# A change to a kernel

A Trainium2 kernel in raw Bass. Each change is traced through the code before it is run; then its result is given, and at the end why.

## The inputs

From the reference program:

~~~python
D_MODEL = 1024
BATCH = 1
SEQ = 512
DEPTH = 2
CHUNK = 64
EPS = 1e-6
ROPE_THETA = 10000.0
MASK_VALUE = -1e30
A_HEADS = 8
A_KV_HEADS = 2
A_HEAD_DIM = 64
A_WIDTH = A_HEADS * A_HEAD_DIM
A_KV_WIDTH = A_KV_HEADS * A_HEAD_DIM
WINDOW = 128
WINDOW_CHUNKS = WINDOW // CHUNK
B_GROUPS = 8
B_GROUP_DIM = 64
B_WIDTH = B_GROUPS * B_GROUP_DIM
B_BLOCK = 128
C_HEADS = 4
C_KEY_DIM = 128
C_VAL_DIM = 128
C_WIDTH = C_HEADS * C_KEY_DIM
N_BRANCH = 3
BRANCH_WIDTH = 512
IN_SIZES = (A_WIDTH, A_KV_WIDTH, A_KV_WIDTH, A_WIDTH,
            B_WIDTH, B_WIDTH, B_WIDTH,
            C_WIDTH, C_WIDTH, C_WIDTH, C_WIDTH,
            N_BRANCH * D_MODEL)
IN_WIDTH = sum(IN_SIZES)
SPLIT_IDX = tuple(int(i) for i in np.cumsum(IN_SIZES)[:-1])
kernel_name = "hybrid_swa_gmlp_hgrn2_block"
_drawn_inputs = setup_inputs
def setup_inputs(seed: int = 0) -> dict:
    key = jax.random.key(seed)
    ks = jax.random.split(key, 16)
    f32 = jnp.float32
    x = jax.random.normal(ks[0], (BATCH, SEQ, D_MODEL), f32)
    offsets = jax.random.randint(ks[1], (BATCH, 1), 0, 1024, dtype=jnp.int32)
    positions = (offsets + jnp.arange(SEQ, dtype=jnp.int32)[None, :]).astype(jnp.int32)
    w_in = jax.random.normal(ks[2], (DEPTH, D_MODEL, IN_WIDTH), f32) * D_MODEL ** -0.5
    b_merge = jax.random.normal(ks[3], (DEPTH, N_BRANCH, D_MODEL), f32) * 0.1
    w_branch = jax.random.normal(ks[4], (DEPTH, N_BRANCH, BRANCH_WIDTH, D_MODEL), f32) * BRANCH_WIDTH ** -0.5
    w_out = jax.random.normal(ks[5], (DEPTH, D_MODEL, D_MODEL), f32) * (0.5 * D_MODEL ** -0.5)
    norm_g = 1.0 + 0.05 * jax.random.normal(ks[6], (DEPTH, D_MODEL), f32)
    final_g = 1.0 + 0.05 * jax.random.normal(ks[7], (D_MODEL,), f32)
    attn_sinks = 0.5 * jax.random.normal(ks[8], (DEPTH, A_HEADS), f32)
    sp_w = jax.random.normal(ks[9], (DEPTH, B_GROUPS, B_BLOCK, B_BLOCK), f32) * (0.5 * B_BLOCK ** -0.5)
    sp_b = 1.0 + 0.1 * jax.random.normal(ks[10], (DEPTH, B_GROUPS, B_BLOCK), f32)
    sp_ln_g = 1.0 + 0.05 * jax.random.normal(ks[11], (DEPTH, B_WIDTH), f32)
    sp_ln_b = 0.05 * jax.random.normal(ks[12], (DEPTH, B_WIDTH), f32)
    hgrn_lb = jax.random.normal(ks[13], (DEPTH, C_WIDTH), f32)
    hgrn_norm_g = 1.0 + 0.05 * jax.random.normal(ks[14], (DEPTH, C_WIDTH), f32)
    return {"x": x, "positions": positions, "w_in": w_in, "b_merge": b_merge,
            "w_branch": w_branch, "w_out": w_out, "norm_g": norm_g, "final_g": final_g,
            "attn_sinks": attn_sinks, "sp_w": sp_w, "sp_b": sp_b, "sp_ln_g": sp_ln_g,
            "sp_ln_b": sp_ln_b, "hgrn_lb": hgrn_lb, "hgrn_norm_g": hgrn_norm_g}
def setup_inputs(seed=0):
    import zlib
    import numpy as np
    out = dict(_drawn_inputs(seed))
    spreads = {}
    factors = {'b_merge': 5.188,
     'attn_sinks': 62.35,
     'sp_b': 3.819,
     'sp_ln_g': 21.896,
     'sp_ln_b': 22.33,
     'hgrn_norm_g': 5.009}
    for name, (base, spread) in spreads.items():
        noise = np.random.default_rng([zlib.crc32(name.encode()), seed]).standard_normal(out[name].shape)
        drawn = base * np.exp(spread * noise) if base else spread * noise
        out[name] = __import__('jax').numpy.asarray(drawn.astype(out[name].dtype))
    for name, factor in factors.items():
        out[name] = (out[name] * factor).astype(out[name].dtype)
    return out
~~~

## The kernel

This version passes the check below. Parts that the changes do not touch are left out, as marked.

~~~python
from contextlib import ExitStack
import numpy as np
import concourse.bass as bass
from concourse import mybir
DEPTH, T, D = 2, 512, 1024
P = 128
KT = D // P
TB = T // P
A_HEADS, HD = 8, 64
EPS = 1e-6
ROPE_THETA = 10000.0
MASK_VALUE = -1e30
AQ, AK, AV, AG, BU, BV, BG, CQ, CF, CI, CG, MG = (
    int(v) for v in np.cumsum([0, 512, 128, 128, 512, 512, 512, 512, 512, 512, 512, 512]))
UC = 256
KB = 1024
UNITS = ([("q", 0), ("q", 1), ("k", 0), ("v", 0)]
         + [(k, p) for p in range(2) for k in ("cf", "cq", "ci")]
         + [("bv", 0), ("bv", 1), ("ag", 0), ("ag", 1), ("bu", 0), ("bu", 1)]
         + [("bg", 0), ("bg", 1), ("cg", 0), ("cg", 1)]
         + [(k, p * 3 + n) for p in range(4) for n in range(3) for k in ("merge", "mix")]
         + [("out", o) for o in range(4)])
NU = len(UNITS)
JOBS = [(u, t) for u in range(NU) for t in range(1 if UNITS[u][0] in ("k", "v") else 2)]
NJ = len(JOBS)
KIND = [UNITS[u][0] for u, _ in JOBS]
FIRST = {UNITS[u]: n for n, (u, t) in enumerate(JOBS) if t == 0}
JOBS_TO = [max(n for n, (v, _) in enumerate(JOBS) if v == u) + 1 for u in range(NU)]
BY_VECTOR = ("cf", "cq", "ag", "bu", "bg", "cg", "merge", "mix", "out")
EVAC_NO = []
# ... lines 31 to 33 left out
SG_JOBS = [n for n in range(NJ) if KIND[n] in ("ag", "bu", "bg", "cg")]
GATE_JOBS = [n for n in SG_JOBS if KIND[n] != "bu"]
BRANCH = {"ag": 0, "bg": 1, "cg": 2}
LEVELS = 7
DIAG = (12, 25)
PAIRS = ((0,), (1, 2), (3, 4), (5, 6))
ATTN = 7
LATE = {0: 2, 1: 2, 3: 4, 4: 5}
ROPE_AT = (2, 3, 3, 4, 5)
E_POOL, E_VEC, E_OUT = (3, 7), (0, 1, 2, 4, 5, 6), (0, 1, 2, 3, 4, 5, 7, 6)
NJP = 3
WB, RB = 2, 3
assert NU % WB == 0 and NU % RB == 0
def constants():
    c = np.zeros((P, P + 8 * LEVELS + 8), np.float32)
# ... lines 49 to 56 left out
    o = P + 8 * LEVELS
    freq = np.float32(ROPE_THETA) ** (-np.arange(0, HD, 2, dtype=np.float32) / np.float32(HD))
    c[:, o] = np.tile(freq, P // (HD // 2))
    c[:, o + 1] = np.where(np.arange(P) % HD < HD // 2, -2.0, 2.0)
    return c
def build(nc, x, positions, w_in, b_merge, w_branch, w_out, norm_g, final_g, attn_sinks, sp_w, sp_b,
          sp_ln_g, sp_ln_b, hgrn_lb, hgrn_norm_g, consts, out):
    f32, f32r, i32 = mybir.dt.float32, mybir.dt.float32r, mybir.dt.int32
    ALU = mybir.AluOpType
    ACT = mybir.ActivationFunctionType
    AX = mybir.AxisListType.X
    SCALE = HD ** -0.5
    NC_ = consts.shape[1]
    ctx = ExitStack()
    with ctx:
        base = [-(-nc.sbuf_base // 32) * 32]
        def region(kib):
            at = base[0]
            base[0] += int(kib * KB)
            return at
        def at(name, shape, offset, dt=f32):
            return nc.alloc_sbuf_tensor_at(name, shape, dt, offset=offset)
        XT = at("xT", [P, KT, T], region(16))
        HH = at("h_hi", [P, KT, T], r_hh := region(16), f32r)
        HL = at("h_lo", [P, KT, T], region(16), f32r)
        r_raw = region(8 * RB)
        RAW = at("w_raw", [P, RB, KT * UC], r_raw)
        WLO = at("w_lo", [P, RB, KT * UC], r_raw, f32r)
        WHI = at("w_hi", [P, WB, KT * UC], region(8 * WB), f32r)
        r_brh, r_brl = region(24), region(24)
        BRH = at("branch_hi", [P, 3, 4, T], r_brh, f32r)
        BRL = at("branch_lo", [P, 3, 4, T], r_brl, f32r)
        OX = at("branch_out", [P, 3, 4, T], r_brh)
        r_ob, r_oc3 = r_brh + 8 * KB, r_brh + 22 * KB
        SPW = at("sp_w_rows", [P, 8, P], r_ob)
        LNG = at("ln_g", [P, T], r_ob + 4 * KB)
        LNB = at("ln_b", [P, T], r_ob + 6 * KB)
        SPB = at("sp_b_rows", [P, 4, P], r_oc3)
        PR = at("probs", [P, 2, TB, P], r_brl)
        VF = at("v_a_features", [P, T], r_brl)
        VA = at("v_a", [P, TB, P], r_brl + 4 * KB)
        KP = at("k_rot", [P, T], r_brl + 6 * KB)
        BC = [at(f"decay_cum{p}", [P, 2, T], r_brl + (8 + 8 * p) * KB) for p in range(2)]
        KK = [at(f"key_c{p}", [P, 2, T], r_brl + (12 + 8 * p) * KB) for p in range(2)]
        r_scr = region(40)
        YH = at("y_hi", [P, KT, T], r_scr, f32r)
        YL = at("y_lo", [P, KT, T], r_scr + 16 * KB, f32r)
        GM = at("merge_gate", [P, 2, 2, T], r_scr + 32 * KB)
        XTOK = at("x_tokens", [P, TB, D], r_scr)
        QP = at("q_rot", [P, 4, T], r_scr)
        GV = at("gelu_v", [P, TB, T], r_scr)
        PT = at("probsT", [P, 2, T], r_scr + 8 * KB)
        WT = at("sp_wT", [P, 8, P], r_scr + 8 * KB)
        QC = [at(f"query_c{p}", [P, 2, T], r_scr + (12 + 4 * p) * KB) for p in range(2)]
        VC = at("v_c", [P, TB, T], r_scr + 20 * KB)
        XL = [at(f"level_ops{b}", [P, 2 * T], r_scr + (28 + 4 * b) * KB) for b in range(2)]
        KHT = at("k_hatT", [P, 2, 3, P], r_scr + 36 * KB)
        VB = at("v_a_even", [P, TB, P], r_scr + 36 * KB)
        E = [at(f"decay{b}", [P, 2 * T], region(4)) for b in range(2)]
        SS = at("sum_sq", [P, T], base[0] - 2 * KB)
        QS = at("q_halves_swapped", [P, 3, T], base[0] - 8 * KB)
        r_at = region(4)
        AT = at("attnT", [P, 2, T], r_at)
        R1 = at("rope_cos", [P, T], r_at)
        R2 = at("rope_sin", [P, T], r_at + 2 * KB)
        TP = at("product", [P, 2, T], r_at)
        ST = at("state", [P, 2, 3, P], region(3))
        r_sg = region(4)
        SG = at("gate", [P, 2, T], r_sg)
        QR = at("q_raw", [P, 3, T], r_sg)
        TT = at("full", [P, 2, T], r_tt := region(4))
        KS = at("k_groups_swapped", [P, T], r_tt + 2 * KB)
        CST = at("consts", [P, NC_], region(NC_ * 4 / KB))
        ONE = at("ones", [P, P], region(0.5))
        RS = at("rstd", [P, T], region(2))
        COS = at("cos", [P, T], region(2))
        SIN = at("sin", [P, T], region(2))
        base[0] = -(-base[0] // 32) * 32
        small = at("small", [P, 260], region(1040 / KB))
        assert DEPTH == 2
        assert base[0] <= nc.sbuf_usable_end, (base[0], nc.sbuf_usable_end)
        VL = small[:, 0:96].rearrange("p (l c) -> p l c", l=2)
        VC48 = small[:, 96:144]
        SK, NSK = small[:, 152:160], small[:, 160:168]
        MX, NM, SM, ES, DN, RD = (small[:, 168 + 8 * c:176 + 8 * c].rearrange("p (h t) -> p h t", h=2)
                                  for c in range(6))
        BS = small[:, 216:240].rearrange("p (b s) -> p b s", b=4)
        MV = small[:, 240:248].rearrange("p (b s) -> p b s", b=4)
        RL = small[:, 248:252]
        EP = small[:, 252:253]
        PIH = small[:, 253:254]
        RT = small[:, 254:258]
        VR = at("vec_rows", [96, P], r_brl)
        LBT = at("lb_work", [P, 64], r_brl + 1 * KB)
        POSI = at("pos_int", [P, T], r_brh, i32)
        ANG = at("angle", [P, T], r_brh + 2 * KB)
        TRN = at("turns", [P, T], r_brh + 4 * KB)
        SH = at("sin_half", [P, T], r_brh + 6 * KB)
        CH = at("cos_half", [P, T], r_brh + 8 * KB)
        OUT = at("out_tokens", [P, TB, D], r_hh)
        FGB = at("final_g_rows", [P, D], r_hh + 16 * KB)
        ID = CST[:, 0:P]
        FREQ, SIGN2 = (CST[:, P + 8 * LEVELS + c:P + 8 * LEVELS + c + 1] for c in (0, 1))
        def mask(lev):
            return CST[:, P + 8 * lev:P + 8 * (lev + 1)].bitcast(mybir.dt.uint8)
        ng = VC48[:, 0:8]
        bm = VC48[:, 8:32]
        hng, lb, oml, noml = (VC48[:, c:c + 4] for c in (32, 36, 40, 44))
        PJ = [ctx.enter_context(nc.psum_tensor(f"pj{b}", [P, T], f32)) for b in range(NJP)]
        M = [ctx.enter_context(nc.psum_tensor(f"mx{b}", [P, T], f32)) for b in range(5)]
        def sem(name):
            return ctx.enter_context(nc.semaphore(name))
        layer_sems = []
        def lsem(name):
            layer_sems.append(sem(name))
            return layer_sems[-1]
        layer_done = lsem("layer_done")
        raw_in = [lsem(f"raw_in{b}") for b in range(RB)]
        side_in = lsem("side_in")
        w_hi, w_lo, w_lo_vec = lsem("w_hi"), lsem("w_lo"), lsem("w_lo_vec")
        pj_done = lsem("pj_done")
        act_evac, vec_evac = lsem("act_evac"), lsem("vec_evac")
        norm_sum, rstd_ready = lsem("norm_sum"), lsem("rstd_ready")
        vT_done, va_ready = lsem("vT_done"), lsem("va_ready")
        clamped, vb_ready, sg_ready, gm_ready = (
            lsem(n) for n in ("clamped", "vb_ready", "sg_ready", "gm_ready"))
        vec_step, act_step, pool_step = lsem("vec_step"), lsem("act_step"), lsem("pool_step")
        vecs_ready = lsem("vecs_ready")
        rope_done, k_swapped = lsem("rope_done"), lsem("k_swapped")
        scores_done, negmax_ready, exp_done = lsem("scores_done"), lsem("negmax_ready"), lsem("exp_done")
        probs_ready, pT_done, pT_evac, pv_done = lsem("probs_ready"), lsem("pT_done"), lsem("pT_evac"), lsem("pv_done")
        oa_evac, first_zero = lsem("oa_evac"), lsem("first_zero")
        sig_ready, logf_ready = lsem("sig_ready"), lsem("logf_ready")
        c_keys = lsem("c_keys")
        diff_done, decay_ready, ops_ready = lsem("diff_done"), lsem("decay_ready"), lsem("ops_ready")
        lev_done, at_evac = lsem("lev_done"), lsem("at_evac")
        khat_ready, khT_done, khT_evac = lsem("khat_ready"), lsem("khT_done"), lsem("khT_evac")
        upd_done, state_ready, oc_done = lsem("upd_done"), lsem("state_ready"), lsem("oc_done")
        oc_evac, ocn_done, oc_rstd, oc_ready = lsem("oc_evac"), lsem("ocn_done"), lsem("oc_rstd"), lsem("oc_ready")
        wT_done, wT_evac, wT_ready = lsem("wT_done"), lsem("wT_evac"), lsem("wT_ready")
        ln_stats, ln_rstd, ln_scaled, gv_ready = lsem("ln_stats"), lsem("ln_rstd"), lsem("ln_scaled"), lsem("gv_ready")
        sv_done = lsem("sv_done")
        gated, br_hi, br_lo = lsem("gated"), lsem("br_hi"), lsem("br_lo")
        y_full, y_hi, y_lo = lsem("y_full"), lsem("y_hi"), lsem("y_lo")
        sq_ready, ss_added = lsem("sq_ready"), lsem("ss_added")
        first_num, last_num = layer_sems[0].num, layer_sems[-1].num
        assert last_num - first_num + 1 == len(layer_sems)
        layer_go, layer_seen = sem("layer_go"), sem("layer_seen")
        first_in = [sem(f"first_in{u}") for u in range(RB)]
        xg_hi, xg_lo = sem("xg_hi"), sem("xg_lo")
        first_hi, first_lo, first_lo_vec = sem("first_hi"), sem("first_lo"), sem("first_lo_vec")
        ss_ready = sem("ss_ready")
        x_in = [sem(f"x_in{j}") for j in range(KT // 2)]
        vec_in, cst_in, pos_in = sem("vec_in"), sem("cst_in"), sem("pos_in")
        fill_done, xT_done, xT_evac = sem("fill_done"), sem("xT_done"), sem("xT_evac")
        pro_step = sem("pro_step")
        p_half = sem("p_half")
        p_vec, p_act, p_sq, p_ss = sem("p_vec"), sem("p_act"), sem("p_sq"), sem("p_ss")
        vecT_done, p_diff, p_exp, p_trig, p_sin = sem("vecT_done"), sem("p_diff"), sem("p_exp"), sem("p_trig"), sem("p_sin")
        fg_in = sem("fg_in")
        e_sum, e_rstd, e_tr, e_scaled = (sem(n) for n in ("e_sum", "e_rstd", "e_tr", "e_scaled"))
        e_evac, e_evac_pool, out_sent = sem("e_evac"), sem("e_evac_pool"), sem("out_sent")
        def out_bank(n):
            return (M[0:4] + PJ + M[4:])[n]
        def bank_of(n):
            return M[n] if n < 2 else PJ[n % NJP]
        def evacuated(eng, n):
            which, value = EVAC_NO[n]
            eng.wait_ge(act_evac if which == "a" else vec_evac, value)
        def unit_load(layer, u):
            kind, i = UNITS[u]
            def w(col, n):
                return w_in[layer, :, col:col + n].rearrange("(k p) c -> p k c", p=P)
            buf = RAW[:, u % RB, :].rearrange("p (k c) -> p k c", c=UC)
            if kind == "mix":
                p, n = divmod(i, 3)
                rows = w_branch[layer, n, :, p * UC:(p + 1) * UC]
                return (buf[:, 0:4, :], rows.rearrange("(k p) c -> p k c", p=P))
            if kind == "out":
                return (buf, w_out[layer, :, i * UC:(i + 1) * UC].rearrange("(k p) c -> p k c", p=P))
            if kind in ("k", "v"):
                return (buf[:, :, 0:P], w(AK if kind == "k" else AV, P))
            if kind == "merge":
                p, n = divmod(i, 3)
                return (buf, w(MG + n * D + p * UC, UC))
            c0 = {"q": AQ, "ag": AG, "cf": CF, "cq": CQ, "ci": CI, "bv": BV, "bu": BU, "bg": BG, "cg": CG}[kind]
            return (buf, w(c0 + i * UC, UC))
        def part(buf, u, half):
            kind = UNITS[u][0]
            kn, cn = (4 if kind == "mix" else KT), (P if kind in ("k", "v") else UC)
            return buf.rearrange("p (k c) -> p k c", c=UC)[:, half * kn // 2:(half + 1) * kn // 2, 0:cn]
        def loaded(u):
            return 16 * (u // RB)
        def load_weights(eng, layer, u):
            eng.dma_start(*unit_load(layer, u)).then_inc(first_in[u], 16)
        def x_bank(k):
            return (M[2:] + PJ)[k % 6]
        block = ctx.enter_context(nc.Block())
        @block.sync
        def _(sp):
            sp.dma_start(CST[:, :], consts[:, :]).then_inc(cst_in, 16)
            for j in range(KT // 2):
                c = slice(2 * j * P, 2 * (j + 1) * P)
                sp.dma_start(XTOK[:, :, c], x[0, :, c].rearrange("(b p) d -> p b d", p=P)).then_inc(x_in[j], 16)
                if j == 1:
                    load_weights(sp, 0, 0)
            for u in range(1, RB):
                load_weights(sp, 0, u)
            sp.wait_ge(p_trig, 1)
            with sp.Fori(0, DEPTH) as layer:
                sp.wait_ge(layer_go, layer + 1)
                sp.sem_inc(layer_seen, 1)
                sp.dma_start(SPW[:, :, :], sp_w[layer].rearrange("g t s -> t g s")).then_inc(side_in, 16)
                sp.dma_start(LNG[:, :], sp_ln_g[layer].partition_broadcast(P)).then_inc(side_in, 16)
                sp.dma_start(LNB[:, :], sp_ln_b[layer].partition_broadcast(P)).then_inc(side_in, 16)
                for g in range(2):
                    sp.dma_start(SPB[g * HD:(g + 1) * HD, :, :],
                                 sp_b[layer].rearrange("(c g) t -> g c t", g=2)[g].partition_broadcast(HD))\
                      .then_inc(side_in, 16)
                sp.dma_start(SK, attn_sinks[layer].partition_broadcast(P)).then_inc(side_in, 16)
                for u in range(RB, NU):
                    sp.wait_ge(pj_done, JOBS_TO[u - RB])
                    sp.dma_start(*unit_load(layer, u)).then_inc(raw_in[u % RB], 16)
                for u in range(RB):
                    sp.wait_ge(pj_done, JOBS_TO[NU - RB + u])
                    load_weights(sp, DEPTH - 1, u)
                sp.drain().then_inc(layer_done, 1)
            sp.wait_ge(xg_lo, (DEPTH + 1) * KT)
            sp.dma_start(FGB[:, :], final_g.partition_broadcast(P)).then_inc(fg_in, 16)
            for n in E_OUT:
                half, tb = divmod(n, TB)
                c = slice(half * T, (half + 1) * T)
                if n in E_POOL:
                    sp.wait_ge(e_evac_pool, E_POOL.index(n) + 1)
                else:
                    sp.wait_ge(e_evac, E_VEC.index(n) + 1)
                sp.dma_start(out[0, tb * P:(tb + 1) * P, c], OUT[:, tb, c]).then_inc(out_sent, 16)
            sp.wait_ge(out_sent, 16 * 2 * TB)
        @block.tensor
        def _(pe):
            pe.wait_ge(cst_in, 16)
            for k in range(KT):
                if k % 2 == 0:
                    pe.wait_ge(x_in[k // 2], 16)
                if k >= 6:
                    pe.wait_ge(xT_evac, k - 5)
                for tb in range(TB):
                    last = pe.transpose(x_bank(k)[:, tb * P:(tb + 1) * P], XTOK[:, tb, k * P:(k + 1) * P], ID)
                last.then_inc(xT_done, 1)
                if k == 1:
                    pe.wait_ge(vec_in, 16 * 4)
                    pe.transpose(M[0][:, 0:80], VR[0:80, :], CST[0:80, 0:80]).then_inc(vecT_done, 1)
            pe.wait_ge(fill_done, 1)
            def operands(n):
                u, t = JOBS[n]
                kind, i = UNITS[u]
                wh = WHI[:, u % WB, :].rearrange("p (k c) -> p k c", c=UC)
                wl = WLO[:, u % RB, :].rearrange("p (k c) -> p k c", c=UC)
                if kind == "mix":
                    return bank_of(n), wh, wl, BRH[:, i % 3], BRL[:, i % 3], 4
                if kind == "out":
                    return bank_of(n), wh, wl, YH, YL, KT
                return bank_of(n), wh, wl, HH, HL, KT
            def claim(n, layer):
                u, t = JOBS[n]
                if t == 0 and u < 2:
                    pe.wait_ge(first_lo, 2 * layer + u + 1)
                    pe.wait_ge(first_lo_vec, 2 * layer + u + 1)
                elif t == 0:
                    pe.wait_ge(w_lo, u - 1)
                    pe.wait_ge(w_lo_vec, u - 1)
                if n >= NJP + 2:
                    evacuated(pe, n - NJP)
            def three(bank, wh, wl, ah, al, first, final):
                pe.matmul(bank, wh, ah, start=first, stop=False)
                pe.matmul(bank, wh, al, start=False, stop=False)
                return pe.matmul(bank, wl, ah, start=False, stop=final)
# ... lines 334 to 370 left out
            def transpose_values():
                evacuated(pe, FIRST[("v", 0)])
                for tb in range(TB):
                    last = pe.transpose(M[2][:, tb * P:(tb + 1) * P], VF[:, tb * P:(tb + 1) * P], ID)
                last.then_inc(vT_done, 1)
            def scores(j):
# ... lines 377 to 381 left out
                for tb in range(TB):
# ... lines 383 to 387 left out
                    for rows, cols, queries, held in parts:
                        for half in range(2):
                            d = slice(half * HD, (half + 1) * HD)
                            keys = KP if j // 2 == half else KS
                            last = pe.matmul(M[half][rows, cols], QP[d, j, queries], keys[d, held],
                                             start=True, stop=True)
                last.then_inc(scores_done, 1)
            def transpose_probs(j):
                pe.wait_ge(probs_ready, j + 1)
                for half in range(2):
                    for tb in range(TB):
                        last = pe.transpose(M[half][:, tb * P:(tb + 1) * P], PR[:, half, tb, :], ID)
                last.then_inc(pT_done, 1)
            def attend(j):
# ... lines 402 to 405 left out
                else:
                    pe.wait_ge(oa_evac, j)
                v = slice(j // 2 * HD, (j // 2 + 1) * HD)
                for tb in range(TB):
                    for values, q0 in ((VB, tb * P), (VA, tb * P + 64)):
                        for half in range(2):
                            o = slice(half * HD, (half + 1) * HD)
                            last = pe.matmul(M[2][o, q0:q0 + 64], values[:, tb, v], PT[:, half, q0:q0 + 64],
                                             start=True, stop=True)
                last.then_inc(pv_done, 1)
            def diagonal(p):
                evacuated(pe, FIRST[("cq", p)] + 1)
                pe.wait_ge(c_keys, p + 1)
                if p == 1:
# ... lines 420 to 448 left out
            def transpose_khat(p):
                pe.wait_ge(khat_ready, p + 1)
                pe.wait_ge(at_evac, (LEVELS + 1) * (p + 1))
                for hh in range(2):
                    for c in range(3):
                        last = pe.transpose(M[3 + hh][:, c * P:(c + 1) * P], KK[p][:, hh, c * P:(c + 1) * P], ID)
                last.then_inc(khT_done, 1)
            def state_updates(p):
                pe.wait_ge(khT_evac, p + 1)
                evacuated(pe, FIRST[("ci", p)] + 1)
                for hh in range(2):
                    h = 2 * p + hh
                    for c in range(3):
                        last = pe.matmul(M[3 + hh][:, c * P:(c + 1) * P], KHT[:, hh, c, :],
                                         VC[:, c, h * P:(h + 1) * P], start=True, stop=True)
                last.then_inc(upd_done, 1)
# ... lines 465 to 476 left out
            def head_norm(p):
                pe.wait_ge(oc_evac, p + 1)
                for hh in range(2):
                    last = pe.matmul(M[3 + hh][:, :], ONE[:, :], AT[:, hh, :], start=True, stop=True)
                last.then_inc(ocn_done, 1)
            def transpose_spatial():
                pe.wait_ge(side_in, 16 * 6)
                pe.wait_ge(pT_evac, A_HEADS // 2)
                for g in range(8):
                    last = pe.transpose(M[g // 4][:, (g % 4) * P:(g % 4 + 1) * P], SPW[:, g, :], ID)
                last.then_inc(wT_done, 1)
            def spatial(ct):
# ... lines 489 to 495 left out
                for nb in range(TB):
                    for g in range(2):
                        c = (2 * ct + g) * HD
                        last = pe.matmul(bank[g * HD:(g + 1) * HD, nb * P:(nb + 1) * P], GV[:, nb, c:c + HD],
                                         WT[:, 2 * ct + g, :], start=True, stop=True)
                last.then_inc(sv_done, 1)
# ... lines 502 to 552 left out
        def _(act):
            steps = [0]
            def chained(ins):
                steps[0] += 1
                ins.then_inc(act_step, 1)
                act.wait_ge(act_step, steps[0])
            act.dma_start(VR[0:16, :], norm_g.rearrange("l (k p) -> (l k) p", p=P)).then_inc(vec_in, 16)
            act.dma_start(VR[16:64, :], b_merge.rearrange("l n (k p) -> (l n k) p", p=P)).then_inc(vec_in, 16)
            act.dma_start(VR[64:72, :], hgrn_norm_g.rearrange("l (k p) -> (l k) p", p=P)).then_inc(vec_in, 16)
            act.dma_start(VR[72:80, :], hgrn_lb.rearrange("l (k p) -> (l k) p", p=P)).then_inc(vec_in, 16)
            def scaled_hi(k, layer):
                return act.activation(HH[:, k, :], XT[:, k, :], ACT.Copy, scale=VL[:, layer, k:k + 1])
            def split_first(u, value):
                act.wait_ge(first_in[u], value)
                for half in range(2):
                    act.activation(part(WHI[:, u, :], u, half), part(RAW[:, u, :], u, half), ACT.Copy)\
                       .then_inc(first_hi, 1)
            act.wait_ge(p_vec, 1)
            for k in range(KT):
                if k == 2:
                    split_first(0, 16)
                act.wait_ge(xT_done, k + 1)
                act.activation(XT[:, k, :], x_bank(k)[:, :], ACT.Copy).then_inc(xT_evac, 1)
                act.wait_ge(xT_evac, k + 1)
                scaled_hi(k, 0).then_inc(xg_hi, 1)
            split_first(1, 16)
            act.wait_ge(fill_done, 1)
            act.wait_ge(p_half, 1)
            act.activation(SH[:, :], ANG[:, :], ACT.Sin)
            act.activation(CH[:, :], TRN[:, :], ACT.Sin, bias=PIH, scale=-1.0).then_inc(p_sin, 1)
            act.wait_ge(p_diff, 1)
            act.activation(LBT[:, 12:20], LBT[:, 4:12], ACT.Exp).then_inc(p_exp, 1)
            def rsqrt(dst, src, scale):
                chained(act.activation(dst, src, ACT.Ln, bias=EP, scale=scale))
                return act.activation(dst, dst, ACT.Exp, scale=-0.5)
            def split_hi(u, layer):
                if u < RB:
                    act.wait_ge(first_in[u], 16 * (layer + 1))
                else:
                    act.wait_ge(raw_in[u % RB], loaded(u))
                if u >= WB:
                    act.wait_ge(pj_done, JOBS_TO[u - WB])
                for half in range(2):
                    act.activation(part(WHI[:, u % WB, :], u, half), part(RAW[:, u % RB, :], u, half), ACT.Copy)\
                       .then_inc(w_hi, 1)
            def evac(n):
                u, t = JOBS[n]
                kind, i = UNITS[u]
                src = bank_of(n)[:, :]
                done = act_evac
                if kind in BY_VECTOR:
                    return
                act.wait_ge(pj_done, n + 1)
                if kind in ("q", "k"):
                    if n >= 3:
                        act.wait_ge(rope_done, n - 2)
                    for a in range(0, P, HD):
                        b, c = a + HD // 2, a + HD
                        act.activation(QS[a:b, n % 3, :], src[b:c], ACT.Copy)
                        act.activation(QS[b:c, n % 3, :], src[a:b], ACT.Copy)
                    act.activation(QR[:, n % 3, :], src, ACT.Copy).then_inc(done, 1)
                elif kind == "v":
                    act.activation(VF[:, :], src, ACT.Copy).then_inc(done, 1)
                else:
                    if kind == "bv" and i == 0 and t == 0:
                        act.wait_ge(scores_done, A_HEADS // 2)
                    dst, fn = (VC, ACT.Copy) if kind == "ci" else (GV, ACT.Gelu_apprx_tanh)
                    for b in range(2):
                        tb = 2 * t + b
                        last = act.activation(dst[:, tb, i * UC:(i + 1) * UC], src[:, b * UC:(b + 1) * UC], fn,
                                              scale=RT[:, tb:tb + 1])
                    last.then_inc(done, 1)
            def values():
                act.wait_ge(vT_done, 1)
                for b in range(TB):
                    last = act.activation(VA[:, b, :], M[2][:, b * P:(b + 1) * P], ACT.Copy, scale=RT[:, b:b + 1])
                last.then_inc(va_ready, 1)
            def swap_keys():
                act.wait_ge(rope_done, 5)
                for a, b in ((0, HD), (HD, 0)):
                    last = act.activation(KS[a:a + HD, :], KP[b:b + HD, :], ACT.Copy)
                last.then_inc(k_swapped, 1)
            def gate(n):
                s = SG_JOBS.index(n)
                evacuated(act, n)
                fn = ACT.Gelu_apprx_tanh if KIND[n] == "bu" else ACT.Silu
                act.activation(SG[:, s % 2, :], SG[:, s % 2, :], fn).then_inc(sg_ready, 1)
            def merge_gate(n):
                u, t = JOBS[n]
                i = UNITS[u][1]
                p, b = divmod(i, 3)
                c = 8 * b + 2 * p + t
                evacuated(act, n)
                act.activation(GM[:, i % 2, t, :], GM[:, i % 2, t, :], ACT.Sigmoid, bias=bm[:, c:c + 1])\
                   .then_inc(gm_ready, 1)
            def softmax_exp(j):
                if j == 0:
                    act.wait_ge(side_in, 16 * 6)
                act.wait_ge(negmax_ready, j + 1)
                if j >= 1:
                    act.wait_ge(pT_done, j)
                for half in range(2):
                    for tb in range(TB):
                        act.activation(PR[:, half, tb, :], M[half][:, tb * P:(tb + 1) * P], ACT.Exp,
                                       bias=NM[:, half, tb:tb + 1], scale=SCALE, accum_out=SM[:, half, tb:tb + 1])
                    last = act.activation(ES[:, half, :], NM[:, half, :], ACT.Exp,
                                          bias=SK[:, 2 * j + half:2 * j + half + 1])
                last.then_inc(exp_done, 1)
            def probsT_out(j):
                act.wait_ge(pT_done, j + 1)
                if j >= 1:
                    act.wait_ge(pv_done, j)
                for half in range(2):
                    last = act.activation(PT[:, half, :], M[half][:, :], ACT.Copy)
                last.then_inc(pT_evac, 1)
            def forget(p):
                act.wait_ge(clamped, p + 1)
                act.activation(KK[p][:, :, :], BC[p][:, :, :], ACT.Sigmoid).then_inc(sig_ready, 1)
                act.wait_ge(sig_ready, p + 1)
                for hh in range(2):
                    h = 2 * p + hh
                    last = act.activation(BC[p][:, hh, :], KK[p][:, hh, :], ACT.Ln,
                                          bias=lb[:, h:h + 1], scale=oml[:, h:h + 1])
                last.then_inc(logf_ready, 1)
            def decay_exp(p, lev):
                act.wait_ge(diff_done, (LEVELS + 1) * p + lev + 1)
                act.activation(E[lev % 2][:, :], E[lev % 2][:, :], ACT.Exp).then_inc(decay_ready, 1)
            def block_exp(p):
                act.wait_ge(diff_done, (LEVELS + 1) * (p + 1))
                act.wait_ge(ops_ready, LEVELS * (p + 1))
                act.activation(E[1][:, 0:6 * P], E[1][:, 0:6 * P], ACT.Exp)
                act.activation(E[0][:, :], BC[p][:, :, :].rearrange("p h t -> p (h t)"), ACT.Exp)\
                   .then_inc(decay_ready, 1)
            def khatT_out(p):
                act.wait_ge(khT_done, p + 1)
                if p == 1:
                    act.wait_ge(upd_done, 1)
                for hh in range(2):
                    last = act.activation(KHT[:, hh, :, :], M[3 + hh][:, 0:3 * P].rearrange("p (c d) -> p c d", c=3),
                                          ACT.Copy)
                last.then_inc(khT_evac, 1)
            def recurrent_evac(p):
                act.wait_ge(oc_done, p + 1)
                for hh in range(2):
                    act.activation(OX[:, 2, 2 * p + hh, :], M[3 + hh][:, :], ACT.Copy)
                    last = act.activation(AT[:, hh, :], M[3 + hh][:, :], ACT.Square)
                last.then_inc(oc_evac, 1)
            def head_rstd(p):
                act.wait_ge(ocn_done, p + 1)
                for hh in range(2):
                    last = act.activation(AT[:, hh, :], M[3 + hh][:, :], ACT.Ln, bias=EP, scale=1.0 / P)
                chained(last)
                act.activation(AT[:, :, :], AT[:, :, :], ACT.Exp, scale=-0.5).then_inc(oc_rstd, 1)
            def spatialT_out():
                act.wait_ge(wT_done, 1)
                act.wait_ge(pv_done, A_HEADS // 2)
                for b in range(2):
                    last = act.activation(WT[:, 4 * b:4 * b + 4, :],
                                          M[b][:, :].rearrange("p (g t) -> p g t", g=4), ACT.Copy)
                last.then_inc(wT_evac, 1)
            def ln_rsqrt():
                act.wait_ge(ln_stats, 1)
                rsqrt(RL, MV[:, :, 1], 1.0).then_inc(ln_rstd, 1)
            def branch_hi(n):
                gi = GATE_JOBS.index(n)
                act.wait_ge(gated, SG_JOBS.index(n) + 1)
                kind = KIND[n]
                ct = n - FIRST[(kind, 0)]
                act.activation(BRH[:, BRANCH[kind], ct, :], TT[:, gi % 2, :], ACT.Copy).then_inc(br_hi, 1)
            def y_high(m):
                act.wait_ge(y_full, m + 1)
                act.activation(YH[:, m, :], TT[:, m % 2, :], ACT.Copy).then_inc(y_hi, 1)
            def next_x(m):
                evacuated(act, FIRST[("out", 0)] + m)
                if m >= 2:
                    act.wait_ge(ss_added, m - 1)
                act.activation(TP[:, m % 2, :], XT[:, m, :], ACT.Square).then_inc(sq_ready, 1)
                scaled_hi(m, DEPTH - 1).then_inc(xg_hi, 1)
            def token_rstd():
                act.wait_ge(norm_sum, 1)
                act.activation(RT, M[3][:, 0:TB], ACT.Ln, bias=EP, scale=1.0 / D)
                chained(act.activation(RS[:, :], M[4][:, :], ACT.Ln, bias=EP, scale=1.0 / D))
                act.activation(RT, RT, ACT.Exp, scale=-0.5)
                act.activation(RS[:, :], RS[:, :], ACT.Exp, scale=-0.5).then_inc(rstd_ready, 1)
                act.wait_ge(rstd_ready, 1)
# ... lines 738 to 786 left out
            for n in E_POOL:
                half, tb = divmod(n, TB)
                act.wait_ge(e_rstd, 1)
                act.wait_ge(e_tr, n + 1)
                act.activation(OUT[:, tb, half * T:(half + 1) * T], out_bank(n)[:, :], ACT.Copy,
                               scale=RT[:, tb:tb + 1]).then_inc(e_scaled, 1)
        @block.gpsimd
        def _(pool):
# ... lines 795 to 799 left out
            def sub(dst, full, hi):
                return pool.tensor_tensor(out=dst, in0=full, in1=hi.bitcast(f32), op=ALU.subtract)
            def split_lo(u):
                pool.wait_ge(w_hi, 2 * (u - 1) - 1)
                sub(part(WLO[:, u % RB, :], u, 0), part(RAW[:, u % RB, :], u, 0), part(WHI[:, u % WB, :], u, 0))\
                    .then_inc(w_lo, 1)
            def split_first(u, value):
                pool.wait_ge(first_hi, value)
                sub(part(WLO[:, u, :], u, 0), part(RAW[:, u, :], u, 0), part(WHI[:, u, :], u, 0))\
                    .then_inc(first_lo, 1)
# ... lines 810 to 817 left out
            def ln_affine():
                pool.wait_ge(side_in, 16 * 6)
                pool.wait_ge(ln_scaled, 1)
                pool.tensor_tensor(out=GV[:, :, :], in0=GV[:, :, :], op=ALU.mult,
                                   in1=LNG[:, :].unsqueeze(1).to_broadcast([P, TB, T])).then_inc(pool_step, 1)
                pool.wait_ge(pool_step, 1)
                pool.tensor_tensor(out=GV[:, :, :], in0=GV[:, :, :], op=ALU.add,
                                   in1=LNB[:, :].unsqueeze(1).to_broadcast([P, TB, T])).then_inc(gv_ready, 1)
            def branch_lo(n):
                gi = GATE_JOBS.index(n)
                pool.wait_ge(br_hi, gi + 1)
                kind = KIND[n]
                ct = n - FIRST[(kind, 0)]
                if kind == "bg" and ct == 0:
                    pool.wait_ge(oc_done, 1)
                if kind == "cg" and ct == 0:
                    pool.wait_ge(oc_done, 2)
                sub(BRL[:, BRANCH[kind], ct, :], TT[:, gi % 2, :], BRH[:, BRANCH[kind], ct, :]).then_inc(br_lo, 1)
            def y_low(m):
                pool.wait_ge(y_hi, m + 1)
                sub(YL[:, m, :], TT[:, m % 2, :], YH[:, m, :]).then_inc(y_lo, 1)
# ... lines 839 to 864 left out
        def _(dve):
            steps = [0]
            def chained(ins):
                steps[0] += 1
                ins.then_inc(vec_step, 1)
                dve.wait_ge(vec_step, steps[0])
            psteps = [0]
            def pchain(ins):
                psteps[0] += 1
                ins.then_inc(pro_step, 1)
                dve.wait_ge(pro_step, psteps[0])
# ... lines 876 to 903 left out
            def scaled_lo(k, layer, value):
                dve.wait_ge(xg_hi, value)
                return dve.scalar_tensor_tensor(out=HL[:, k, :], in0=XT[:, k, :], scalar=VL[:, layer, k:k + 1],
                                                in1=HH[:, k, :].bitcast(f32), op0=ALU.mult, op1=ALU.subtract)
            def split_first(u, value):
                dve.wait_ge(first_hi, value)
                dve.tensor_tensor(out=part(WLO[:, u, :], u, 1), in0=part(RAW[:, u, :], u, 1),
                                  in1=part(WHI[:, u, :], u, 1).bitcast(f32), op=ALU.subtract).then_inc(first_lo_vec, 1)
            def square_added(k):
                dve.wait_ge(p_sq, k + 1)
                if k == 0:
                    dve.tensor_copy(SS[:, :], TP[:, 0, :]).then_inc(p_ss, 1)
                    return
                dve.wait_ge(p_ss, k)
                add = dve.tensor_tensor(out=SS[:, :], in0=SS[:, :], in1=TP[:, k % 2, :], op=ALU.add)
                add.then_inc(ss_ready if k == KT - 1 else p_ss, 1)
# ... lines 920 to 946 left out
            def evac(n):
                u, t = JOBS[n]
                kind, i = UNITS[u]
                if kind not in BY_VECTOR:
                    return
                src = bank_of(n)[:, :]
                dve.wait_ge(pj_done, n + 1)
                if kind in ("cf", "cq"):
                    dst = (BC if kind == "cf" else QC)[i]
                    dve.tensor_tensor(out=dst[:, t, :], in0=src, in1=RS[:, :], op=ALU.mult).then_inc(vec_evac, 1)
                elif n in SG_JOBS:
                    s = SG_JOBS.index(n)
                    if s >= 2:
                        dve.wait_ge(gated, s - 1)
                    else:
                        dve.wait_ge(rope_done, 5)
                    dve.tensor_tensor(out=SG[:, s % 2, :], in0=src, in1=RS[:, :], op=ALU.mult).then_inc(vec_evac, 1)
                elif kind == "merge":
                    if i >= 2:
                        evacuated(dve, FIRST[("mix", i - 2)] + t)
                    dve.tensor_tensor(out=GM[:, i % 2, t, :], in0=src, in1=RS[:, :], op=ALU.mult)\
                       .then_inc(vec_evac, 1)
                elif kind == "mix":
                    p, b = divmod(i, 3)
                    dve.wait_ge(gm_ready, 2 * i + t + 1)
                    if b == 0:
                        if p == 0:
                            dve.wait_ge(br_lo, 12)
                            dve.wait_ge(oc_ready, 2)
                        else:
                            dve.wait_ge(y_lo, 2 * p)
                        dve.tensor_tensor(out=TT[:, t, :], in0=src, in1=GM[:, i % 2, t, :], op=ALU.mult)\
                           .then_inc(vec_evac, 1)
                        return
                    dve.tensor_tensor(out=TP[:, t, :], in0=src, in1=GM[:, i % 2, t, :], op=ALU.mult)\
                       .then_inc(vec_evac, 1)
                    evacuated(dve, n)
                    add = dve.tensor_tensor(out=TT[:, t, :], in0=TT[:, t, :], in1=TP[:, t, :], op=ALU.add)
                    if b == 2:
                        add.then_inc(y_full, 1)
                    else:
                        chained(add)
                else:
                    m = 2 * i + t
                    dve.tensor_tensor(out=XT[:, m, :], in0=src, in1=XT[:, m, :], op=ALU.add).then_inc(vec_evac, 1)
            def split_lo(u):
                dve.wait_ge(w_hi, 2 * (u - 1))
                dve.tensor_tensor(out=part(WLO[:, u % RB, :], u, 1), in0=part(RAW[:, u % RB, :], u, 1),
                                  in1=part(WHI[:, u % WB, :], u, 1).bitcast(f32), op=ALU.subtract).then_inc(w_lo_vec, 1)
            def rope(r):
                evacuated(dve, r)
                if r >= 1:
                    dve.wait_ge(rope_done, r)
                else:
                    dve.wait_ge(rstd_ready, 1)
                dst = QP[:, r, :] if r < 4 else KP[:, :]
                dve.tensor_tensor(out=R1[:, :], in0=QR[:, r % 3, :], in1=COS[:, :], op=ALU.mult)
                chained(dve.tensor_tensor(out=R2[:, :], in0=QS[:, r % 3, :], in1=SIN[:, :], op=ALU.mult))
                chained(dve.tensor_tensor(out=R1[:, :], in0=R1[:, :], in1=R2[:, :], op=ALU.add))
                dve.tensor_tensor(out=dst, in0=R1[:, :], in1=RS[:, :], op=ALU.mult).then_inc(rope_done, 1)
            def values_even():
                dve.wait_ge(va_ready, 1)
                dve.tensor_copy(VB[0:64, :, :], VA[0:64, :, :])
                dve.tensor_copy(VB[64:128, 1:TB, :], VA[64:128, 0:TB - 1, :]).then_inc(vb_ready, 1)
            def clamp(p):
                evacuated(dve, FIRST[("cf", p)] + 1)
                dve.tensor_scalar(BC[p][:, :, :], BC[p][:, :, :], -44.0, None, ALU.max).then_inc(clamped, 1)
            def neg_max(j):
                dve.wait_ge(scores_done, j + 1)
                for half in range(2):
                    last = dve.memset(M[half][0:64, 64:128], MASK_VALUE)
                chained(last)
                if j >= 1:
                    dve.wait_ge(negmax_ready, j)
                for half in range(2):
                    last = dve.reduce_max(MX[:, half, :], M[half][:, :].rearrange("p (b k) -> p b k", b=TB), AX)
                chained(last)
                if j >= 1:
                    dve.wait_ge(exp_done, j)
                for half in range(2):
                    last = dve.tensor_scalar(NM[:, half, :], MX[:, half, :], -SCALE,
                                             NSK[:, 2 * j + half:2 * j + half + 1], ALU.mult, ALU.min)
                last.then_inc(negmax_ready, 1)
            def normalise(j):
                dve.wait_ge(exp_done, j + 1)
                if j >= 1:
                    dve.wait_ge(probs_ready, j)
                chained(dve.tensor_tensor(out=DN, in0=SM, in1=ES, op=ALU.add))
                chained(dve.reciprocal(RD, DN))
                dve.tensor_tensor(out=PR[:, :, :, :].rearrange("p h b k -> p (h b) k"),
                                  in0=PR[:, :, :, :].rearrange("p h b k -> p (h b) k"),
                                  in1=RD.rearrange("p h t -> p (h t)").unsqueeze(2).to_broadcast([P, 2 * TB, P]),
                                  op=ALU.mult).then_inc(probs_ready, 1)
            def attn_out(j):
                dve.wait_ge(pv_done, j + 1)
                dve.tensor_copy(OX[:, 0, j, :], M[2][:, :]).then_inc(oa_evac, 1)
            def keys_and_sums(p):
                dve.wait_ge(logf_ready, p + 1)
                for hh in range(2):
                    h = 2 * p + hh
                    dve.tensor_scalar(KK[p][:, hh, :], KK[p][:, hh, :], noml[:, h:h + 1], oml[:, h:h + 1],
                                      ALU.mult, ALU.add)
                for hh in range(2):
                    for tb in range(TB):
                        b = BC[p][:, hh, tb * P:(tb + 1) * P]
                        last = dve.tensor_tensor_scan(b, ONE[:, :], b, 0.0, ALU.mult, ALU.add)
                last.then_inc(c_keys, 1)
                dve.wait_ge(c_keys, p + 1)
            def halves(a, s):
                return a.rearrange("p (b u s) -> p b u s", u=2, s=s)
# ... lines 1057 to 1069 left out
            def operands(p, lev):
# ... lines 1071 to 1079 left out
                if lev == 0:
                    evacuated(dve, FIRST[("cq", p)] + 1)
                dve.tensor_tensor(out=o[:, :, 1, :], in0=q[:, :, 1, :], in1=e[:, :, 1, :], op=ALU.mult)\
                   .then_inc(ops_ready, 1)
# ... lines 1084 to 1098 left out
            def take_level(p, lev):
                s = 64 >> lev
                dve.wait_ge(lev_done, (LEVELS + 1) * p + lev + 2)
                dve.wait_ge(at_evac, (LEVELS + 1) * p + lev + 1)
                src = M[3 + lev % 2]
                if lev == 0:
                    at5 = AT[:, :, :].rearrange("p h (c v t) -> p (h c) v t", v=2, t=P)
                    for v in range(2):
                        last = dve.tensor_copy(at5[0:64, :, v, 64:128],
                                               src[v * 64:v * 64 + 64, 0:4 * 64].rearrange("p (c t) -> p c t", t=64))
                    last.then_inc(at_evac, 1)
                    return
                nb = 32 // s
                at6 = AT[:, :, :].rearrange("p h (c v b u s) -> p (h c) v b u s", v=2, u=2, s=s, b=nb)
                for half in range(2):
# ... lines 1114 to 1116 left out
                    last = dve.copy_predicated(at6[rows, :, half, :, 1, :], msk,
                                               src[rows, 0:2 * TB * 32].rearrange("p (c b s) -> p c b s", b=nb, s=s))
                last.then_inc(at_evac, 1)
            def block_diffs(p):
                b = BC[p][:, :, :].rearrange("p h (c t) -> p h c t", t=P)
                dve.wait_ge(ops_ready, LEVELS * (p + 1) - 1)
                for hh in range(2):
                    last = dve.tensor_tensor(out=E[1][:, hh * 3 * P:(hh + 1) * 3 * P].rearrange("p (c t) -> p c t", t=P),
                                             in0=b[:, hh, 0:3, P - 1:P].to_broadcast([P, 3, P]),
                                             in1=b[:, hh, 0:3, :], op=ALU.subtract)
                last.then_inc(diff_done, 1)
            def decayed(p):
                dve.wait_ge(decay_ready, (LEVELS + 1) * (p + 1))
                dve.wait_ge(lev_done, (LEVELS + 1) * p + 1)
                dve.wait_ge(ops_ready, LEVELS * (p + 1))
                for hh in range(2):
                    dve.tensor_tensor(out=KK[p][:, hh, 0:3 * P], in0=KK[p][:, hh, 0:3 * P],
                                      in1=E[1][:, hh * 3 * P:(hh + 1) * 3 * P], op=ALU.mult)
                dve.tensor_tensor(out=QC[p][:, :, :].rearrange("p h t -> p (h t)"),
                                  in0=QC[p][:, :, :].rearrange("p h t -> p (h t)"), in1=E[0][:, :], op=ALU.mult)\
                   .then_inc(khat_ready, 1)
# ... lines 1138 to 1152 left out
            def head_scaled(p):
                dve.wait_ge(oc_rstd, p + 1)
                for hh in range(2):
                    h = 2 * p + hh
                    last = dve.scalar_tensor_tensor(out=OX[:, 2, h, :], in0=OX[:, 2, h, :], scalar=hng[:, h:h + 1],
                                                    in1=AT[:, hh, :], op0=ALU.mult, op1=ALU.mult)
                last.then_inc(oc_ready, 1)
            def spatial_mask():
                dve.wait_ge(wT_evac, 1)
                dve.memset(WT[64:128, :, 0:64], 0.0).then_inc(wT_ready, 1)
            def layer_norm_stats():
                evacuated(dve, FIRST[("bv", 1)] + 1)
                for tb in range(TB):
                    last = dve.bn_stats(BS[:, tb, :], GV[:, tb, :])
                chained(last)
                for tb in range(TB):
                    last = dve.bn_aggr(MV[:, tb, :], BS[:, tb, :])
                last.then_inc(ln_stats, 1)
            def layer_norm_scale():
                dve.wait_ge(ln_rstd, 1)
                for tb in range(TB):
                    last = dve.tensor_scalar(GV[:, tb, :], GV[:, tb, :], MV[:, tb, 0:1], RL[:, tb:tb + 1],
                                             ALU.subtract, ALU.mult)
                last.then_inc(ln_scaled, 1)
# ... lines 1177 to 1202 left out
            def next_x(m, layer):
                dve.wait_ge(sq_ready, m + 1)
                if m == 0:
                    dve.wait_ge(state_ready, 2)
                    dve.tensor_copy(SS[:, :], TP[:, 0, :]).then_inc(ss_added, 1)
                else:
                    dve.wait_ge(ss_added, m)
                    add = dve.tensor_tensor(out=SS[:, :], in0=SS[:, :], in1=TP[:, m % 2, :], op=ALU.add)
                    add.then_inc(ss_ready if m == KT - 1 else ss_added, 1)
                scaled_lo(m, DEPTH - 1, (layer + 1) * KT + m + 1).then_inc(xg_lo, 1)
            def sinks():
                dve.wait_ge(side_in, 16 * 6)
                chained(dve.tensor_scalar(NSK, SK, -1.0, None, ALU.mult))
# ... lines 1216 to 1288 left out
_INS = ["x", "positions", "w_in", "b_merge", "w_branch", "w_out", "norm_g", "final_g", "attn_sinks", "sp_w",
        "sp_b", "sp_ln_g", "sp_ln_b", "hgrn_lb", "hgrn_norm_g"]
def kernel(**inputs):
# ... lines 1292 to 1298 left out
    args = {n[3:]: nc.dram_tensor(n, a.shape, _mybir.dt.from_np(a.dtype), kind="ExternalInput").ap()
            for n, a in arrays.items()}
    o = nc.dram_tensor("out_0", (1, T, D), _mybir.dt.float32, kind="ExternalOutput").ap()
# ... lines 1302 to 1304 left out
~~~

## The check

Each version is built for the chip and then run in the instruction-level simulator with its race detector on. The run must end, and the outputs must be finite and agree with the reference within bounds. A version can fail by a data race, a semaphore race, a deadlock, NaN or inf, wrong values, a read of memory that it has not written, or a refusal by the build. The simulator fills memory that was never written with NaN and refuses most reads of bytes that still belong to an earlier tile. The race detector takes semaphore waits and drains, with what follows from them, as order. Queue order serves between TensorE's matmuls and transposes, except in the row-tile case below; on another engine it does not order a compute instruction's write after an earlier compute instruction's read, whatever the distance. It also counts as data races, when nothing orders them, two engines on one PSUM bank and 32-partition quadrant, reads included; two matmuls from different row tiles of one tiling mode into one bank and quadrant; and two Pool instructions in which different Q7 cores both read or both write the same 16 partitions, the cores being counted from each operand's start partition. A wait on an engine's compute instruction covers its earlier compute instructions. Most reads of SBUF or PSUM bytes last written under another tensor's name are refused, padding included.

## Change 1, to the kernel above

~~~diff
--- before.py
+++ after.py
@@ -183,6 +183,7 @@
         vec_step, act_step, pool_step = lsem("vec_step"), lsem("act_step"), lsem("pool_step")
         vecs_ready = lsem("vecs_ready")
         rope_done, k_swapped = lsem("rope_done"), lsem("k_swapped")
+        qs_in = [lsem(f"qs_in{b}") for b in range(3)]
         scores_done, negmax_ready, exp_done = lsem("scores_done"), lsem("negmax_ready"), lsem("exp_done")
         probs_ready, pT_done, pT_evac, pv_done = lsem("probs_ready"), lsem("pT_done"), lsem("pT_evac"), lsem("pv_done")
         oa_evac, first_zero = lsem("oa_evac"), lsem("first_zero")
@@ -263,6 +264,12 @@
             for u in range(1, RB):
                 load_weights(sp, 0, u)
             sp.wait_ge(p_trig, 1)
+            def swap_halves(n):
+                evacuated(sp, n)
+                for a in range(0, P, HD):
+                    b, c = a + HD // 2, a + HD
+                    sp.dma_start(QS[a:b, n % 3, :], QR[b:c, n % 3, :]).then_inc(qs_in[n % 3], 16)
+                    sp.dma_start(QS[b:c, n % 3, :], QR[a:b, n % 3, :]).then_inc(qs_in[n % 3], 16)
             with sp.Fori(0, DEPTH) as layer:
                 sp.wait_ge(layer_go, layer + 1)
                 sp.sem_inc(layer_seen, 1)
@@ -277,6 +284,8 @@
                 for u in range(RB, NU):
                     sp.wait_ge(pj_done, JOBS_TO[u - RB])
                     sp.dma_start(*unit_load(layer, u)).then_inc(raw_in[u % RB], 16)
+                    for n in {RB: (0, 1), RB + 1: (2, 3), RB + 2: (4,)}.get(u, ()):
+                        swap_halves(n)
                 for u in range(RB):
                     sp.wait_ge(pj_done, JOBS_TO[NU - RB + u])
                     load_weights(sp, DEPTH - 1, u)
@@ -606,10 +615,6 @@
                 if kind in ("q", "k"):
                     if n >= 3:
                         act.wait_ge(rope_done, n - 2)
-                    for a in range(0, P, HD):
-                        b, c = a + HD // 2, a + HD
-                        act.activation(QS[a:b, n % 3, :], src[b:c], ACT.Copy)
-                        act.activation(QS[b:c, n % 3, :], src[a:b], ACT.Copy)
                     act.activation(QR[:, n % 3, :], src, ACT.Copy).then_inc(done, 1)
                 elif kind == "v":
                     act.activation(VF[:, :], src, ACT.Copy).then_inc(done, 1)
@@ -999,6 +1004,7 @@
                     dve.wait_ge(rope_done, r)
                 else:
                     dve.wait_ge(rstd_ready, 1)
+                dve.wait_ge(qs_in[r % 3], 64 * (r // 3 + 1))
                 dst = QP[:, r, :] if r < 4 else KP[:, :]
                 dve.tensor_tensor(out=R1[:, :], in0=QR[:, r % 3, :], in1=COS[:, :], op=ALU.mult)
                 chained(dve.tensor_tensor(out=R2[:, :], in0=QS[:, r % 3, :], in1=SIN[:, :], op=ALU.mult))
~~~

### Trace

1. Hunks in order.
 - Semaphores: three new layer semaphores, `qs_in[0..2]`, created between `k_swapped` and `scores_done`.
 - Sync, definition: `swap_halves(n)` waits for job n's evacuation, then issues four DMAs of [32, 512] fp32 from `QR[:, n % 3]` to `QS[:, n % 3]`, each adding 16 to `qs_in[n % 3]`.
 - Sync, loop: swaps 0 and 1 follow the load of u=3, swaps 2 and 3 follow u=4, swap 4 follows u=5.
 - Scalar `evac`: the four PSUM-to-`QS` copies per job are removed; the `QR` copy stays.
 - Vector `rope`: an added wait `qs_in[r % 3] >= 64 * (r // 3 + 1)`.

2. Job numbering. `UNITS` begins q0, q1, k, v, cf0, cq0, so jobs 0,1 are u=0; 2,3 are u=1; 4 is u=2 (k has one job); 5 is u=3; 6,7 are u=4. `JOBS_TO` begins 2, 4, 5, 6, 8. Hence the ropes r=0..4 match jobs 0..4, and the map {3: (0,1), 4: (2,3), 5: (4,)} covers each exactly once per layer.

3. Does the moved copy give the same data? For a=0, b=32 and c=64: `QS[0:32] <- QR[32:64]` and `QS[32:64] <- QR[0:32]`; a=64 does likewise for 64..127. The removed lines wrote `src[b:c]` and `src[a:b]` to the same places, and `QR` is an unscaled copy of `src`. All 128 partitions of a slot are written under the name `QS` before rope reads it, and the source was last written under `QR`. Contents and names agree.

4. Operand legality. Both sides are SBUF with partitions in dim 0, fp32 to fp32, so no cast is involved and the Sync queue may issue them; the Trainium skill's DMA page bars DMA from PSUM, and the change indeed reads `QR` and not the bank. Descriptors are few: 32 rows of 2 KiB. Nothing to refuse.

5. Semaphore counts. Slot 0 serves n=0 and 3, slot 1 serves 1 and 4, slot 2 serves 2. Each swap adds 4*16 = 64. Rope 0, 1, 2 wait for 64; rope 3 and 4 wait for 128. Could increments of n=3 help meet rope 0's wait for 64? The Trainium skill's DMA page warns of exactly this sharing among in-flight DMAs. Swap 3 waits `evacuated(sp, 3)`; the Scalar engine's job 3 copy waits `rope_done >= n - 2 = 1`, which rope 0 raises after its own `qs_in` wait. Job 4 waits `rope_done >= 2`, so swap 4 comes after rope 1. At each wait the only possible contributors are the full set it needs.

6. Clearing between layers. The new names come from `lsem`, so the range assert over consecutive numbers still counts them. The clear itself is in left-out lines. Finals are 128, 128 and 64, and ropes 3, 4 and 2 wait for exactly these, so no DMA increment is outstanding once Vector has passed its ropes. Layer 1 counts afresh from zero, as the other layer semaphores do. The printed declarations hold roughly 110 semaphores; three more fit.

7. Reuse of `QR`. The DMA reads `QR[:, n % 3]` after `act_evac` for job n, so the write is complete. Job 3 overwrites slot 0: it waits `rope_done >= 1`, and rope 0 waited for all four of swap 0's completions. Job 4 over slot 1 has the same chain through rope 1. Later `QR` bytes become `SG` and the first 2 KiB of `TT`. The first two gate evacuations wait `rope_done >= 5`, covering every swap since Vector waited for each in turn; `TT` use comes after gates. Closed.

8. Reuse of `QS`. Swap 3 writes slot 0 that rope 0 read: `act_evac` for job 3 follows `rope_done >= 1`, whose increment is on rope 0's last instruction, after the chained R2 product. Swap 4 over slot 1 follows rope 1 equally. `QS` spans base-8 KiB to base-2 KiB, across `E[0]` and half of `E[1]`; `SS` is the top 2 KiB and is untouched. The decay writes to `E` by Vector follow ropes whose R2 products were chained, and every DMA write was waited for. In layer 1 Sync starts after `layer_go`, as the swaps are inside the loop.

9. The removed Scalar copies. They read the bank before the `QR` copy, which carries `act_evac`; the remaining copy still carries it, so PE's claim of the bank at n+3 stays guarded. No increment disappears with the removed block.

10. Does Sync stall in a cycle? At u=3 it waits for `pj_done >= 2`, loads, then waits for evacuations 0 and 1, which have no rope condition. At u=4 it needs `pj_done >= 4`; jobs 0 to 3 use first-unit weights and claim waits on evacuations only from n=5. It loads cf0, then swap 2 needs evacuation 2 (no rope), and swap 3 needs evacuation 3, hence rope 0, hence swap 0 (already issued) and `rstd_ready`. In the passing code `rstd_ready` had to precede evacuation 3, which job 6 claims, so PE reaches the norm sum by job 5. Job 5's weights u=3 are already loaded.

11. At u=5 Sync needs `pj_done >= 5`; job 4 uses u=2, loaded in the prologue or by the previous layer's end. Swap 4 needs evacuation 4, hence rope 1, hence swap 1. What do later loads delay? u=5 now follows evacuation 3 and u=6 follows evacuation 4. `split_hi(5)` already waits `pj_done >= 6`, job 5 claiming evacuation 2; `split_hi(6)` waits `pj_done >= 8`, job 7 claiming evacuation 4. Only `split_hi(5)` ahead of evacuation 3 on the Scalar queue would close a cycle. That queue's order and Vector's are in left-out lines, so this stays a small residue. `ROPE_AT` = (2, 3, 3, 4, 5) asks rope 2 at step 3, needing only `pj_done >= 4`, and rope 4 at step 5, needing job 4; neither requires a later job.

12. Weighing. No fault is certain or visible. The riskiest access is the DMA write of `QS` slot 0 by swap 3 over rope 0's read, closed by `act.wait_ge(rope_done, n - 2)` together with `evacuated(sp, n)`; the read back is closed by the `qs_in` wait. The remaining doubt is a deadlock through the unseen queue order. The forecast is a pass.

Verdict before the run: it passes the check (chance of passing: 86 in 100).

### Result

The version passed the check. It also gave the right result on a Trainium2 chip.

## Why change 1 passed

A near version failed with a semaphore race:

~~~text
SemaphoreRace: DVE (I-4514) waits for semaphore $125 qs_in >= 64, which can be met by SP (I-169) (incremented it to 16), SP (I-170) (incremented it to 32), SP (I-171) (incremented it to 48), SP (I-172) (incremented it to 64) and also by SP (I-174) (incremented it to 80), SP (I-175) (incremented it to 96), SP (I-176) (incremented it to 112), SP (I-177) (incremented it to 128): on hardware the wait may pass after either.
~~~

From that version to this one:

~~~diff
--- before.py
+++ after.py
@@ -184,5 +184,5 @@
         vecs_ready = lsem("vecs_ready")
         rope_done, k_swapped = lsem("rope_done"), lsem("k_swapped")
-        qs_in = lsem("qs_in")
+        qs_in = [lsem(f"qs_in{b}") for b in range(3)]
         scores_done, negmax_ready, exp_done = lsem("scores_done"), lsem("negmax_ready"), lsem("exp_done")
         probs_ready, pT_done, pT_evac, pv_done = lsem("probs_ready"), lsem("pT_done"), lsem("pT_evac"), lsem("pv_done")
@@ -269,6 +269,6 @@
                 for a in range(0, P, HD):
                     b, c = a + HD // 2, a + HD
-                    sp.dma_start(QS[a:b, n % 3, :], QR[b:c, n % 3, :]).then_inc(qs_in, 16)
-                    sp.dma_start(QS[b:c, n % 3, :], QR[a:b, n % 3, :]).then_inc(qs_in, 16)
+                    sp.dma_start(QS[a:b, n % 3, :], QR[b:c, n % 3, :]).then_inc(qs_in[n % 3], 16)
+                    sp.dma_start(QS[b:c, n % 3, :], QR[a:b, n % 3, :]).then_inc(qs_in[n % 3], 16)
             with sp.Fori(0, DEPTH) as layer:
                 sp.wait_ge(layer_go, layer + 1)
@@ -1005,5 +1005,5 @@
                 else:
                     dve.wait_ge(rstd_ready, 1)
-                dve.wait_ge(qs_in, 64 * (r + 1))
+                dve.wait_ge(qs_in[r % 3], 64 * (r // 3 + 1))
                 dst = QP[:, r, :] if r < 4 else KP[:, :]
                 dve.tensor_tensor(out=R1[:, :], in0=QR[:, r % 3, :], in1=COS[:, :], op=ALU.mult)
~~~

The place most likely to break is the completion wait in `rope`. Swaps 0 and 1 go out back to back on Sync, and `evacuated(sp, 1)` does not make Sync wait for swap 0's data. Each swap adds 4 × 16 = 64.

With the near version's single `qs_in`, rope 0's `dve.wait_ge(qs_in, 64 * (r + 1))` waits for 64. The message shows that wait met by I-169 to I-172, and also by I-174 to I-177, which take the count to 128. By the instruction order these are likely swaps 0 and 1. The rule comes from the message and from the DMA page of the Trainium skill: DMAs in flight finish independently, so a wait for one slot's share of a count that another in-flight slot also raises can be met by the other's; the page advises one semaphore per in-flight slot.

Here `qs_in[n % 3]` and `64 * (r // 3 + 1)` give slots 0 and 1 separate counts. Slot 0 is shared only by jobs 0 and 3, and swap 3 needs evacuation 3, hence `act.wait_ge(rope_done, n - 2)` = 1, raised after rope 0's own `qs_in` wait. Job 4 waits for `rope_done` 2 in the same way, and slot 2 is used once. So every increment that could meet a wait belongs to the set it needs. The same `rope_done` waits keep the DMAs from overwriting a `QS` slot still being read.

The trace in hindsight. Step 5 decided it: it asked whether a later swap on the same slot could help meet an earlier wait, and closed that with `rope_done >= n - 2`.

Step 9 is false for n = 0 and 1 where it says "PE's claim of the bank at n+3 stays guarded". `claim` waits only when `n >= NJP + 2`, that is from job 5, and jobs 0 and 1 use `M[0]` and `M[1]`, which jobs 3 and 4 do not use.

Step 11 says too much with "Only `split_hi(5)` ahead of evacuation 3". Vector's `split_lo(5)` waits for `w_hi` 8, which needs `split_hi(5)` and so the load of u=5, now issued after evacuation 3 and hence after rope 0. Placed ahead of rope 0 on the Vector queue, it would close a cycle too.

Step 6 (the clearing), step 8 (`layer_go` and the decay writes) and steps 10 and 11 (queue order, the use of `ROPE_AT`) rested on left-out lines. The pass settles the deadlock doubt of steps 10 and 11 in the simulator, and the chip run also ended with the right result.

To carry over. When engine copies become DMAs into rotating slots, give each in-flight slot its own semaphore, and check that the slot's next DMA is issued only after the consumer's wait on the previous one or, as far as the count alone goes, after the previous one's completion.
